# A change to a kernel

A Trainium2 kernel in Tile for eight cores. Each change is traced through the code before it is run; then its result is given, and at the end why.

## The inputs

From the reference program:

~~~python
D_MODEL = 1024
BATCH = 1
SEQ = 512
DEPTH = 1
CHUNK = 64
Q_BLOCK = 128
MEM_LEN = 256
HEAD_DIM = 64
BR_W = 512
N_BRANCH = 4
A_HEADS = BR_W // (2 * HEAD_DIM)
F_HEADS = BR_W // HEAD_DIM
CONV_W = BR_W
CONV_K = 31
SC_W = BR_W
SC_K = 3
IN_COLS = 3 * BR_W + (3 * BR_W + F_HEADS) + 2 * CONV_W + 3 * SC_W
X_HEADS = 4
X_HEAD_DIM = 128
X_W = X_HEADS * X_HEAD_DIM
D_FF = 2816
FFN_K = 3
EPS = 1e-6
kernel_name = "hybrid_parallel_gated_streaming_encoder"
_drawn_inputs = setup_float32
def setup_float32(seed: int = 0) -> dict:
    key = jax.random.key(0)
    ks = iter(jax.random.split(key, 48))
    L, D = DEPTH, D_MODEL
    def nrm(shape, scale):
        return jax.random.normal(next(ks), shape, jnp.float32) * scale
    def gain(shape):
        return 1.0 + nrm(shape, 0.05)
    return {
        "x": nrm((BATCH, SEQ, D), 1.0),
        "mem": nrm((BATCH, MEM_LEN, D), 1.0),
        "norm_mix_pre": gain((L, D)),
        "norm_mix_post": gain((L, D)),
        "w_in": nrm((L, D, IN_COLS), D ** -0.5),
        "b_fgt": 2.0 + nrm((L, F_HEADS), 0.1),
        "lam_q1": nrm((L, HEAD_DIM), 0.1),
        "lam_k1": nrm((L, HEAD_DIM), 0.1),
        "lam_q2": nrm((L, HEAD_DIM), 0.1),
        "lam_k2": nrm((L, HEAD_DIM), 0.1),
        "diff_norm": gain((L, 2 * HEAD_DIM)),
        "b_glu": nrm((L, 2 * CONV_W), 0.02),
        "conv_dw": nrm((L, CONV_K, CONV_W), CONV_K ** -0.5),
        "conv_dw_b": nrm((L, CONV_W), 0.02),
        "conv_ln_g": gain((L, CONV_W)),
        "conv_ln_b": nrm((L, CONV_W), 0.02),
        "sc_w": nrm((L, SC_K, SC_W), SC_K ** -0.5),
        "w_branch": nrm((L, N_BRANCH, BR_W, D), BR_W ** -0.5),
        "w_gate": nrm((L, D, N_BRANCH * D), D ** -0.5),
        "b_gate": nrm((L, N_BRANCH * D), 0.02),
        "w_out": nrm((L, D, D), D ** -0.5),
        "norm_x_pre": gain((L, D)),
        "norm_x_post": gain((L, D)),
        "norm_mem": gain((L, D)),
        "w_xq": nrm((L, D, X_W), D ** -0.5),
        "w_xkv": nrm((L, D, 2 * X_W), D ** -0.5),
        "w_xo": nrm((L, X_W, D), X_W ** -0.5),
        "norm_ffn_pre": gain((L, D)),
        "norm_ffn_post": gain((L, D)),
        "w_up": nrm((L, D, 2 * D_FF), D ** -0.5),
        "ffn_dw": nrm((L, FFN_K, 2 * D_FF), FFN_K ** -0.5),
        "ffn_dw_b": nrm((L, 2 * D_FF), 0.02),
        "w_down": nrm((L, D_FF, D), D_FF ** -0.5),
    }
def setup_float32(seed=0):
    import zlib
    import numpy as np
    out = dict(_drawn_inputs(seed))
    spreads = {}
    factors = {'b_fgt': 40.664,
     'lam_q1': 200.0,
     'lam_k2': 200.0,
     'b_glu': 7.569,
     'conv_dw_b': 4.499,
     'conv_ln_g': 2.99,
     'conv_ln_b': 8.0,
     'b_gate': 8.0,
     'ffn_dw_b': 4.171,
     'diff_norm': 3.879,
     'lam_k1': 8.0}
    for name, (base, spread) in spreads.items():
        noise = np.random.default_rng([zlib.crc32(name.encode()), seed]).standard_normal(out[name].shape)
        drawn = base * np.exp(spread * noise) if base else spread * noise
        out[name] = __import__('jax').numpy.asarray(drawn.astype(out[name].dtype))
    for name, factor in factors.items():
        out[name] = (out[name] * factor).astype(out[name].dtype)
    return out
def setup_inputs():
    return {k: jnp.asarray(v).astype(jnp.bfloat16) for k, v in setup_float32(0).items()}
~~~

## The kernel

This version passes the check below. Parts that the changes do not touch are left out, as marked.

~~~python
from concourse import mybir
import concourse.bass as bass
from concourse.libnrt import PhysicalAddress, logical_to_physical_core_id, get_dma_mask_from_physical
BF = mybir.dt.bfloat16
F32 = mybir.dt.float32
A = mybir.AluOpType
ACTF = mybir.ActivationFunctionType
AX = mybir.AxisListType
G = [list(range(8))]
EPS = 1e-6
SH = ("core_a", "core_b", "hbm")
def input_shard_spec():
    return {
        "w_branch": (None, None, None, SH),
        "w_xkv": (None, None, SH),
        "w_down": (None, SH, None),
        "conv_dw": (None, None, SH),
        "conv_dw_b": (None, SH),
        "conv_ln_g": (None, SH),
        "conv_ln_b": (None, SH),
        "sc_w": (None, None, SH),
    }
def kernel(tc, ins, outs):
    nc = tc.nc
    V, S, P, T, SY = nc.vector, nc.scalar, nc.gpsimd, nc.tensor, nc.sync
# ... lines 26 to 33 left out
    def after(i, j):
        tc.add_manual_dep(i.ins, j.ins.name, dep_sync, reason="pace")
    def order(i, j):
        tc.add_manual_dep(i.ins, j.ins.name, dep_order, reason="order")
    class Holder:
        def __init__(self, ins):
            self.ins = ins
    class Pinned:
        def __init__(self, eng):
            self.eng, self.last = eng, None
        def __getattr__(self, name):
            f = getattr(self.eng, name)
            def call(*a, **kw):
                i = f(*a, **kw)
                if self.last is not None:
                    order(i, self.last)
                self.last = i
                return i
            return call
    V, S, T, P = Pinned(nc.vector), Pinned(nc.scalar), Pinned(nc.tensor), Pinned(nc.gpsimd)
    ppid = nc.gpsimd.partition_id()
    from contextlib import ExitStack
    with ExitStack() as es:
        C = es.enter_context(tc.sbuf_pool(name="c", bufs=1))
        W = es.enter_context(tc.sbuf_pool(name="w", bufs=1))
        K = es.enter_context(tc.sbuf_pool(name="k", bufs=1))
        R = es.enter_context(tc.sbuf_pool(name="r", bufs=2))
        PM = es.enter_context(tc.psum_pool(name="pm", bufs=2))
        PA = es.enter_context(tc.psum_pool(name="pa", bufs=3))
        PT = es.enter_context(tc.psum_pool(name="pt", bufs=2))
        PS = es.enter_context(tc.psum_pool(name="ps", bufs=1))
        def mm(shape=(128, 512), dt=F32):
            return PM.tile(list(shape), dt, tag="mm", name="mm")
        def sc_(shape=(128, 512), dt=F32):
            return PA.tile(list(shape), dt, tag="sc", name="sc")
        def tp(shape=(128, 1024), dt=BF):
            return PT.tile(list(shape), dt, tag="tp", name="tp")
        def sm(shape=(128, 512), dt=F32):
            return PS.tile(list(shape), dt, tag="sm", name="sm")
        warm = C.tile([128, 512], BF, name="warm")
        V.memset(warm[:], 0.0)
        ident = C.tile([128, 128], BF, name="ident")
        P.memset(ident[:], 1.0)
        P.affine_select(out=ident[:], in_=ident[:], pattern=[[-1, 128]], compare_op=A.is_equal, fill=0.0, base=0, channel_multiplier=1)
        epsc = C.tile([128, 1], F32, name="epsc")
        V.memset(epsc[:], EPS)
        prow = C.tile([8, 128], BF, name="prow")
        V.memset(prow[:], 0.0)
        prow2 = C.tile([24, 128], BF, name="prow2")
        V.memset(prow2[:], 0.0)
        prow3 = C.tile([24, 128], BF, name="prow3")
        stall = K.tile([128, 8, 8], F32, name="stall")
        csall = K.tile([128, 8, 2, 256], BF, name="csall")
        afall = K.tile([128, 8, 512], BF, name="afall")
        xkvall = K.tile([128, 8, 256], BF, name="xkvall")
        mixT = K.tile([128, 8, 64], BF, name="mixT")
        hfall = [K.tile([128, 4, 8, 64], BF, name="hfall%d" % i) for i in range(2)]
        rsb = K.tile([128, 4, 2, 512], BF, name="rsb")
        cc = es.enter_context(tc.collective(
            replica_groups=G, sems=16,
            shared_outs=[stall[:], csall[:], afall[:], xkvall[:], mixT[:], hfall[0][:], hfall[1][:], rsb[:]]))
        def send(sem, dst, src, acq, **kw):
            inc = cc.remote_dma_broadcast_einops(dst, src, remote_sem=cc.sems[sem], **kw)
            t = cc.last_trigger
            t_ins = getattr(t, "ins", t)
            if P.last is not None:
                tc.add_manual_dep(t_ins, P.last.ins.name, dep_order, reason="order")
            P.last = t if hasattr(t, "ins") else Holder(t)
            cc.wait_inc(cc.sems[sem], inc, acquire=[acq])
            return t
        xs = W.tile([128, 4, 1024], BF, name="xs", tag="w3")
        prow1 = C.tile([8, 128], BF, name="prow1")
        nc.scalar.dma_start(out=prow1[:], in_=ins["norm_mix_pre"][0].rearrange("(k p) -> k p", p=128))
        for t in range(4):
            SY.dma_start(out=xs[:, t, :], in_=x[t * 128:(t + 1) * 128, :])
        wqkv = W.tile([128, 8, 386], BF, name="wqkv", tag="w1")
        w_in_r = w_in.rearrange("(k p) c -> p k c", p=128)
        base = (spid // 4) * 1536 + (spid % 4) * 128
        def load_qkv(i):
            SY.dma_start(out=wqkv[:, :, i * 128:(i + 1) * 128], in_=w_in_r[:, :, bass.ds(base + i * 512, 128)])
        load_qkv(2)
        SY.dma_start(out=wqkv[:, :, 384:386], in_=w_in_r[:, :, bass.ds((spid % 4) * 2 + 3072, 2)])
        load_qkv(0)
        load_qkv(1)
        bft = C.tile([128, 2], BF, name="bft")
        SY.dma_start(out=bft[:], in_=ins["b_fgt"][:, bass.ds((spid % 4) * 2, 2)].to_broadcast([128, 2]))
        crow = C.tile([48, 64], BF, name="crow")
        SY.dma_start(out=crow[32:34, :], in_=ins["b_glu"][0].rearrange("(u c) -> u c", u=2)[:, bass.ds(spid * 64, 64)])
        wcs = W.tile([128, 8, 5, 64], BF, name="wcs")
        def load_cs(i):
            SY.dma_start(out=wcs[:, :, i, :], in_=w_in_r[:, :, bass.ds(spid * 64 + (3080 + i * 512), 64)])
        load_cs(0)
        load_cs(1)
        SY.dma_start(out=prow[0:4, :], in_=ins["b_gate"][0].rearrange("(n c) -> n c", n=4)[:, bass.ds(spid * 128, 128)])
        for i in range(2, 5):
            load_cs(i)
        wg = W.tile([128, 8, 4, 128], BF, name="wg", tag="w2")
        wg_r = w_gate.rearrange("(k p) c -> p k c", p=128)
        pace, wxq_lds = [], []
        for n in range(4):
            pace.append(SY.dma_start(out=wg[:, :, n, :], in_=wg_r[:, :, bass.ds(spid * 128 + n * 1024, 128)]))
        ms = K.tile([128, 2, 1024], BF, name="ms")
        pace.append(SY.dma_start(out=ms[:], in_=mem.rearrange("(t p) d -> p t d", p=128)))
        wxkv = W.tile([128, 8, 128], BF, name="wxkv")
        pace.append(SY.dma_start(out=wxkv[:], in_=ins["w_xkv"][0].rearrange("(k p) c -> p k c", p=128)))
        wbr = ins["w_branch"][0]
        wb = W.tile([128, 2, 4, 128], BF, name="wb")
        wbcs = W.tile([128, 8, 128], BF, name="wbcs")
        for n in range(2):
            pace.append(SY.dma_start(out=wb[:, n, :, :], in_=wbr[n].rearrange("(k p) c -> p k c", p=128)))
        for n in range(2):
            pace.append(SY.dma_start(out=wbcs[n * 64:(n + 1) * 64, :, :], in_=wbr[2 + n].rearrange("(k p) c -> p k c", p=64)))
        wo = W.tile([128, 8, 1024], BF, name="wo")
        wo_r = ins["w_out"][0].rearrange("(k p) c -> p k c", p=128)
        for k in range(4):
            (pace if k < 3 else wxq_lds).append(SY.dma_start(out=wo[:, 2 * k:2 * k + 2, :], in_=wo_r[:, 2 * k:2 * k + 2, :]))
        xo_ = K.tile([128, 512], BF, name="xo_")
        for h in range(2):
            SY.dma_start(out=xo_[h * 64:(h + 1) * 64, :], in_=x[bass.ds(spid * 64, 64), h * 512:(h + 1) * 512])
        gb = {}
        for n in ("norm_mix_post", "norm_x_post", "norm_ffn_post"):
            gb[n] = C.tile([128, 512], BF, name="g_" + n)
            for h in range(2):
                SY.dma_start(out=gb[n][h * 64:(h + 1) * 64, :], in_=ins[n][:, h * 512:(h + 1) * 512].to_broadcast([64, 512]))
        wxq = W.tile([128, 8, 512], BF, name="wxq")
        wxq_r = ins["w_xq"][0].rearrange("(k p) c -> p k c", p=128)
        for k in range(2):
            wxq_lds.append(SY.dma_start(out=wxq[:, 4 * k:4 * k + 4], in_=wxq_r[:, 4 * k:4 * k + 4]))
        mask2 = C.tile([128, 2, 128], BF, name="mask2")
        V.memset(mask2[:], 0.0)
        V.memset(mask2[0:64, 0, 64:128], -1e30)
        P.affine_select(out=mask2[:, 1, :], in_=mask2[:, 1, :], pattern=[[-1, 128]], compare_op=A.is_ge, fill=-1e30, base=0, channel_multiplier=1)
        vm2 = C.tile([128, 2, 2, 128], BF, name="vm2")
# ... lines 167 to 169 left out
        ftab = C.tile([128, 2], F32, name="ftab")
        V.memset(ftab[:, 0:1], 0.0)
        V.memset(ftab[:, 1:2], 1.0)
        tri = C.tile([128, 512], F16, name="tri")
        P.memset(tri[:], 1.0)
        P.affine_select(out=tri[:, 0:128], in_=tri[:, 0:128], pattern=[[1, 128]], compare_op=A.is_ge, fill=0.0, base=0, channel_multiplier=-1)
        mhalf = C.tile([128, 4], F32, name="mhalf")
        P.memset(mhalf[:], -0.5)
        onef = C.tile([1, 128], F32, name="onef")
        P.memset(onef[:], 1.0)
        ones1k = C.tile([128, 128], F32, name="ones1k")
        P.memset(ones1k[:], 1.0 / 1024)
        P.dma_start(out=crow[0:31, :], in_=ins["conv_dw"][0])
        P.dma_start(out=crow[31:32, :], in_=ins["conv_dw_b"][:])
        P.dma_start(out=crow[34:35, :], in_=ins["conv_ln_g"][:])
        P.dma_start(out=crow[35:36, :], in_=ins["conv_ln_b"][:])
        P.dma_start(out=crow[36:39, :], in_=ins["sc_w"][0])
        lamt = C.tile([1, 4, 64], BF, name="lamt")
        for i, n in enumerate(("lam_q1", "lam_k1", "lam_q2", "lam_k2")):
            P.dma_start(out=lamt[:, i, :], in_=ins[n][:])
        P.dma_start(out=prow[4:5, :], in_=ins["diff_norm"][:])
        zt = [K.tile([128, 514], BF, name="z%d" % i) for i in range(4)]
        for z in zt:
            P.memset(z[:, 0:2], 0.0)
        vgrp = ppid // 4
        mask = C.tile([128, 128], BF, name="mask")
        P.tensor_copy(mask[:].unsqueeze(1), mask2[:, bass.ds(vgrp, 1), :])
        isF = C.tile([128, 1], F32, name="isF")
        P.tensor_copy(isF[:], ftab[:, bass.ds(vgrp, 1)])
        vm = C.tile([128, 2, 128], BF, name="vm")
        P.tensor_copy(vm[:].unsqueeze(1), vm2[:, bass.ds(vgrp, 1), :, :])
        def keep_warm(n):
            pw = tp((128, 512), F32)
            for _ in range(n):
                T.matmul(pw[:], lhsT=warm[:, 0:128], rhs=warm[:], start=True, stop=True)
        def keep_warm_m(n):
            pw = sc_()
            for _ in range(n):
                T.matmul(pw[:], lhsT=warm[:, 0:128], rhs=warm[:], start=True, stop=True)
        def to_rank0(sems, dst, src):
            ps = [slice(a, a + 32) for a in (0, 64, 32, 96)]
            for arm in tc.SwitchCoreId([mybir.EngineType.Pool]):
                r = arm.logical % 8
                nid = arm.node_id_4
                phys = [logical_to_physical_core_id(arm.logical - r + q, nid, trn_type="TRN2") for q in range(8)]
                to = PhysicalAddress.from_phys(phys[0], node_id=nid)
                masks = [get_dma_mask_from_physical(q, phys[0]) for q in phys]
                for p, s, f in zip(ps, sems, src):
                    cc.remote_dma(dst[p, r], f[p], remote_sem=cc.sems[s], pid=to.pnc, routing_id=to.rid, dma_engine_mask=masks[r])
                if r == 0:
                    for p, s in zip(ps, sems):
                        cc.wait_inc(cc.sems[s], sum(bin(m).count("1") for m in masks), acquire=[dst[p]])
            return ps
        pw = mm()
        for _ in range(11):
            T.matmul(pw[:], lhsT=warm[:, 0:128], rhs=warm[:], start=True, stop=True)
        ss = C.tile([128, 4], F32, name="ss")
        rs = C.tile([128, 4], F32, name="rs")
        hT = W.tile([128, 8, 512], BF, name="hT", tag="w4")
        xn = K.tile([128, 4, 1024], BF, name="xn", tag="b1")
        qT = K.tile([128, 512], BF, name="qT")
        kT = K.tile([128, 512], BF, name="kT")
        v0 = K.tile([128, 4, 128], BF, name="v0")
        v1 = K.tile([128, 4, 128], BF, name="v1")
        fg = K.tile([128, 4, 2], F32, name="fg")
        gmix = C.tile([128, 8], F32, name="gmix")
        def rstd(dst, src, **kw):
            S.activation(dst, src, ACTF.Ln, bias=epsc[:], **kw)
            return S.activation(dst, dst, ACTF.Exp, scale=-0.5)
        def tt(t):
            return slice(t * 128, (t + 1) * 128)
        def square(t):
            sqj = R.tile([128, 1024], BF, name="sqj", tag="st%d" % (t % 2))
            if t % 2 == 0:
                S.activation(sqj[:], xs[:, t, :], ACTF.Square, accum_out=ss[:, t:t + 1])
            else:
                V.tensor_tensor_reduce(sqj[:], xs[:, t, :], xs[:, t, :], 1.0, 0.0, A.mult, A.add, ss[:, t:t + 1])
        def scale(t):
            rstd(rs[:, t:t + 1], ss[:, t:t + 1], scale=1.0 / 1024)
        def xnorm(t):
            V.tensor_scalar(xn[:, t, :], xs[:, t, :], rs[:, t:t + 1], None, A.mult)
        pts_ = {}
        def turn(t):
            pts_[t] = ab = [tp([128, 5, 128]), mm([128, 3, 128], BF)]
            for k in range(8):
                T.transpose(ab[k // 5][:, k % 5, :], xn[:, t, k * 128:(k + 1) * 128], ident[:])
        def evict(t):
            a, b = pts_[t]
            V.tensor_tensor(hT[:, 0:5, tt(t)], a[:], gmix[:, 0:5].unsqueeze(2).to_broadcast([128, 5, 128]), A.mult)
            for k in range(5, 8):
                S.activation(hT[:, k, tt(t)], b[:, k - 5, :], ACTF.Copy, scale=gmix[:, k:k + 1])
        pvs = {}
        def vproj(t):
            bb = t % 2
            if bb == 0:
                pvs[t // 2] = (sm, sc_)[t // 2]([128, 2, 130])
            for k in range(8):
                T.matmul(pvs[t // 2][:, bb, :], lhsT=hT[:, k, tt(t)], rhs=wqkv[:, k, 256:386], start=(k == 0), stop=(k == 7))
        def fget(b):
            V.tensor_copy(fg[:, 2 * b:2 * b + 2, :], pvs[b][:, :, 128:130])
        def vevict(b):
            V.tensor_tensor(v0[:, 2 * b:2 * b + 2, :], pvs[b][:, :, 0:128], vm[:, 0:1, :].to_broadcast([128, 2, 128]), A.mult)
            V.tensor_tensor(v1[:, 2 * b:2 * b + 2, :], pvs[b][:, :, 0:128], vm[:, 1:2, :].to_broadcast([128, 2, 128]), A.mult)
        pqk = [sc_(), sc_()]
        def qk(i, t0, t1):
            cols = slice(t0 * 128, t1 * 128)
            for k in range(8):
                T.matmul(pqk[i][:, cols], lhsT=wqkv[:, k, i * 128:(i + 1) * 128], rhs=hT[:, k, cols], start=(k == 0), stop=(k == 7),
                         skip_group_check=True)
        identf = C.tile([128, 128], F32, name="identf")
        V.tensor_copy(identf[:], ident[:])
        pairs = C.tile([128, 64], F32, name="pairs")
        V.tensor_tensor(pairs[:], identf[:, 0:64], identf[:, 64:128], A.add)
        pair = C.tile([128, 2, 64], F32, name="pair")
        V.tensor_scalar(pair[:], pairs[:].unsqueeze(1).to_broadcast([128, 2, 64]), 1.0 / 1024, None, A.mult)
        square(0)
        square(1)
# ... lines 287 to 289 left out
        turn(0)
        pp1 = mm([128, 8], BF)
        T.transpose(pp1[:, 0:8], prow1[:], ident[0:8, 0:8])
        square(3)
# ... lines 294 to 313 left out
        isA = C.tile([128, 1], F32, name="isA")
        V.tensor_scalar(isA[:], isF[:], -1.0, 1.0, A.mult, A.add)
        isF8 = C.tile([128, 1], F32, name="isF8")
        V.tensor_scalar(isF8[:], isF[:], -8.0, None, A.mult)
        expo = C.tile([128, 1], F32, name="expo")
        V.tensor_scalar(expo[:], isA[:], -0.5, None, A.mult)
        qk(0, 0, 4)
        f1 = C.tile([128, 4, 2], F32, name="f1")
        V.tensor_tensor(f1[:], fg[:], bft[:].unsqueeze(1).to_broadcast([128, 4, 2]), A.add)
        fa = C.tile([128, 4, 2], F32, name="fa")
        V.scalar_tensor_tensor(fa[:], f1[:], -1.0, f1[:], A.mult, A.max)
        fe = C.tile([128, 4, 2], F32, name="fe")
        S.activation(fe[:], fa[:], ACTF.Exp, scale=-1.0)
        fl = C.tile([128, 4, 2], F32, name="fl")
        lnop = S.activation(fl[:], fe[:], ACTF.Ln, bias=1.0)
        V.tensor_scalar(f1[:], f1[:], 0.0, None, A.min)
        V.tensor_tensor(f1[:], f1[:], fl[:], A.subtract)
        fhl = C.tile([128, 4, 2], F16, name="fhl")
        V.tensor_scalar(fhl[:], f1[:], isF8[:], 60000.0, A.mult, A.min)
        S.copy(qT[:], pqk[0][:])
        lp = C.tile([1, 2, 64], F32, name="lp")
        V.tensor_tensor(lp[:], lamt[:].rearrange("p (a b) c -> p a b c", b=2)[:, :, 0, :],
                        lamt[:].rearrange("p (a b) c -> p a b c", b=2)[:, :, 1, :], A.mult)
        lsum = C.tile([1, 2], F32, name="lsum")
        V.tensor_reduce(lsum[:], lp[:], AX.X, A.add)
        lex = C.tile([1, 2], F32, name="lex")
# ... lines 340 to 342 left out
        nlam = C.tile([1, 1], F32, name="nlam")
        V.tensor_tensor(nlam[:], lex[:, 1:2], lex[:, 0:1], A.subtract)
        V.tensor_scalar(nlam[:], nlam[:], -0.2, None, A.add)
        cb = K.tile([128, 2, 512], F32, name="cb")
        pcb = [mm(), mm()]
        for h in range(2):
            ps = pcb[h]
            for b in range(4):
                T.matmul(ps[:, b * 128:512], lhsT=fhl[:, b, h:h + 1].to_broadcast([128, 128]),
                         rhs=tri[:, 0:512 - b * 128], start=(b == 0), stop=(b == 3), skip_group_check=True)
        V.tensor_copy(kT[:], pqk[1][:])
        S.activation(C.tile([128, 1], F32, name="dtanh")[:], epsc[:], ACTF.Tanh)
        S.copy(cb[:, 0, :], pcb[0][:])
        S.copy(cb[:, 1, :], pcb[1][:])
        afT = K.tile([128, 512], BF, name="afT")
        sct, pet, rst, avt, ybt = {}, {}, {}, {}, {}
        def a_scores(i):
            L = 128 * (i + 1)
            if i == 0:
                sct[8] = [sc_(), sc_()]
            if i < 2:
                sct[i] = sc = [t[:, i * 128:i * 128 + L] for t in sct[8]]
            else:
                sct[i] = sc = [sc_(), sc_()]
            for c in range(2):
                T.matmul(sc[c][:, 0:L], lhsT=qT[c * 64:(c + 1) * 64, i * 128:(i + 1) * 128], rhs=kT[c * 64:(c + 1) * 64, 0:L],
                         start=True, stop=False, skip_group_check=True)
            for c in range(2):
                T.matmul(sc[c][:, L - 128:L], lhsT=ident[:], rhs=mask[:], start=False, stop=True, skip_group_check=True)
        def a_exp(i):
            L = 128 * (i + 1)
            rst[i] = rsum = C.tile([128, 2], F32, name="rsum%d" % i)
            nmx = C.tile([128, 2], F32, name="nmx%d" % i)
            pet[i] = pe = R.tile([128, 2, 512], BF, name="pe")
            for c in range(2):
                st = R.tile([128, 512], F32, name="st%d" % c)
                V.tensor_tensor_reduce(st[:, 0:L], sct[i][c][:, 0:L], cb[:, c, 0:L], -0.125, 3e38, A.add, A.min, nmx[:, c:c + 1])
                S.activation(pe[:, c, 0:L], st[:, 0:L], ACTF.Exp, bias=nmx[:, c:c + 1], scale=-1.0, accum_out=rsum[:, c:c + 1])
        ptst = {}
        def a_turn(i):
            for c in range(2):
                ptp = tp([128, 4, 128])
                for j in range(i + 1):
                    T.transpose(ptp[:, j, :], pet[i][:, c, j * 128:(j + 1) * 128], ident[:])
                ptst[i, c] = pts = R.tile([128, 4, 128], BF, name="pts%d" % c)
                if c == 0:
                    V.tensor_copy(pts[:, 0:i + 1, :], ptp[:, 0:i + 1, :])
                else:
                    S.copy(pts[:, 0:i + 1, :], ptp[:, 0:i + 1, :])
        def a_values(i):
            avt[i] = av = (sc_ if i == 3 else sm)([128, 2, 128])
            for c in range(2):
                vv = (v0, v1)[c]
                for j in range(i + 1):
                    T.matmul(av[:, c, :], lhsT=ptst[i, c][:, j, :], rhs=vv[:, j, :], start=(j == 0), stop=(j == i))
        def a_norm(i):
            rsum, av = rst[i], avt[i]
            V.reciprocal(rsum[:], rsum[:])
            V.tensor_tensor(rsum[:, 1:2], rsum[:, 1:2], coef[:], A.mult)
            ya = C.tile([128, 128], F32, name="ya%d" % i)
            V.tensor_scalar(ya[:], av[:, 0, :], rsum[:, 0:1], None, A.mult)
            V.scalar_tensor_tensor(ya[:], av[:, 1, :], rsum[:, 1:2], ya[:], A.mult, A.add)
            ysq = C.tile([128, 128], F32, name="ysq%d" % i)
            yss = C.tile([128, 1], F32, name="yss%d" % i)
            V.tensor_tensor_reduce(ysq[:], ya[:], ya[:], 1.0 / 128, EPS, A.mult, A.add, yss[:])
            P.tensor_tensor(yss[:], yss[:], expo[:], A.pow)
            return ya, yss
        def a_scale(i, ya, yss):
            ybt[i] = yb = C.tile([128, 128], BF, name="yb%d" % i)
            P.tensor_scalar(yb[:], ya[:], yss[:], None, A.mult)
        def a_out(i):
            yt = tp([128, 128])
            T.transpose(yt[:], ybt[i][:], ident[:])
            S.activation(afT[:, i * 128:(i + 1) * 128], yt[:], ACTF.Copy, scale=geff[:])
        psg = mm([128, 2, 256])
        def c_in(i, ks=range(8)):
            for k in ks:
                for th in range(2):
                    T.matmul(psg[th * 64:(th + 1) * 64, i, :], lhsT=wcs[:, k, i, :], rhs=hT[:, k, th * 256:(th + 1) * 256],
                             start=(k == 0), stop=(k == 7), tile_position=(0, th * 64))
# ... lines 423 to 427 left out
        coeft = C.tile([128, 2], F32, name="coeft")
        V.memset(coeft[:], 1.0)
        V.tensor_copy(coeft[:, 0:1], lps[:])
        coef = C.tile([128, 1], F32, name="coef")
# ... lines 432 to 435 left out
        ccol = C.tile([128, 39], F32, name="ccol")
        V.tensor_copy(ccol[:], ccp[:, 0:39])
        chalf = C.tile([128, 39], F32, name="chalf")
        V.tensor_scalar(chalf[:], ccol[:], 0.5, None, A.mult)
        cw = C.tile([128, 16], BF, name="cw")
# ... lines 441 to 443 left out
        id2 = C.tile([128, 64], BF, name="id2")
        V.tensor_copy(id2[:], pairs[:])
        dw2 = C.tile([128, 16, 64], BF, name="dw2")
        P.tensor_tensor(dw2[:], id2[:].unsqueeze(1).to_broadcast([128, 16, 64]), cw[:].unsqueeze(2).to_broadcast([128, 16, 64]), A.mult)
        cbias = C.tile([128, 1], F32, name="cbias")
        P.memset(cbias[64:128, :], 0.0)
        V.tensor_copy(cbias[0:64, :], ccol[0:64, 31:32])
        id2x = C.tile([128, 65], BF, name="id2x")
# ... lines 452 to 458 left out
        pcol = C.tile([128, 5], F32, name="pcol")
        V.tensor_copy(pcol[:], pp2[:, 0:5])
        bgh = C.tile([128, 4], F32, name="bgh")
        V.tensor_scalar(bgh[:], pcol[:, 0:4], 0.5, None, A.mult)
        geff = C.tile([128, 1], F32, name="geff")
# ... lines 464 to 466 left out
        glu = K.tile([128, 256], BF, name="glu")
# ... lines 468 to 470 left out
        u2 = K.tile([128, 542], BF, name="u2")
# ... lines 472 to 478 left out
        w2 = K.tile([128, 258], BF, name="w2")
# ... lines 480 to 491 left out
        for row, c0, w, o in ((0, 256, 64, 0), (1, 320, 32, 0), (1, 320, 32, 64)):
# ... lines 493 to 496 left out
        def s_in(i):
            if i == 2:
                pss[0] = mm([128, 2, 256])
            if i == 4:
                pss[1] = mm([128, 256])
            dst = pss[1][:] if i == 4 else pss[0][:, i - 2, :]
            for k in range(8):
                for th in range(2):
                    T.matmul(dst[th * 64:(th + 1) * 64, :], lhsT=wcs[:, k, i, :], rhs=hT[:, k, th * 256:(th + 1) * 256],
                             start=(k == 0), stop=(k == 7), tile_position=(0, th * 64))
# ... lines 507 to 511 left out
        def c_dw(m0):
            for m in range(m0, m0 + 8):
                a = m % 2
                T.matmul(pc[a * 64:(a + 1) * 64, :], lhsT=dw2[:, m, :], rhs=u2[:, 2 * m:2 * m + 512],
                         start=(m < 2), stop=(m >= 14), tile_position=(0, a * 64))
# ... lines 517 to 523 left out
        ycT = K.tile([128, 512], BF, name="ycT")
# ... lines 525 to 534 left out
        ysqc = K.tile([128, 4, 64], F32, name="ysqc")
        S.activation(ysqc[:], pyc[:, :, 0:64], ACTF.Square)
        yv = K.tile([128, 4, 64], F32, name="yv")
        S.copy(yv[:], pyc[:, :, 0:64])
        y2 = a_norm(2)
        stm = C.tile([128, 2, 4], F32, name="stm")
# ... lines 541 to 546 left out
        sxb = K.tile([128, 2, 256], BF, name="sxb")
# ... lines 548 to 550 left out
        gate = K.tile([128, 4, 512], BF, name="gate")
        pgs = {}
        def g_mm(n, h):
            if h == 0:
                pgs[n] = sc_()
            for k in range(h * 4, h * 4 + 4):
                T.matmul(pgs[n][:], lhsT=wg[:, k, n, :], rhs=hT[:, k, :], start=(k == 0), stop=(k == 7))
        def g_ev(n):
            S.activation(gate[:, n, :], pgs[n][:], ACTF.Tanh, bias=bgh[:, n:n + 1], scale=0.5)
            V.tensor_scalar(gate[:, n, :], gate[:, n, :], 0.5, 0.5, A.mult, A.add)
# ... lines 561 to 568 left out
        stt = C.tile([128, 2, 4], F32, name="stt")
        V.tensor_reduce(stt[:].rearrange("p a b -> p (a b)"), stall[:].rearrange("p r s -> p s r"), AX.X, A.add)
        V.tensor_scalar(stt[:], stt[:], 1.0 / 512, None, A.mult)
        var = C.tile([128, 4], F32, name="var")
# ... lines 573 to 579 left out
        yS = K.tile([128, 256], BF, name="yS")
# ... lines 581 to 586 left out
        mss = C.tile([128, 2], F32, name="mss")
        mT = K.tile([128, 8, 256], BF, name="mT")
        for t in range(2):
            sqj = R.tile([128, 1024], BF, name="sqj", tag="st%d" % (t % 2))
            S.activation(sqj[:], ms[:, t, :], ACTF.Square, accum_out=mss[:, t:t + 1])
        yn = K.tile([128, 4, 64], BF, name="yn")
# ... lines 593 to 599 left out
        dd = K.tile([128, 256], BF, name="dd")
        V.tensor_scalar(dd[:], pyn[:].rearrange("p a t -> p (a t)"), chalf[:, 34:35], chalf[:, 35:36], A.mult, A.add)
        tc_ = K.tile([128, 256], BF, name="tc_")
        ctanh = S.activation(tc_[:], dd[:], ACTF.Tanh)
        yC = K.tile([128, 256], BF, name="yC")
# ... lines 605 to 615 left out
        ncol = C.tile([128, 24], F32, name="ncol")
# ... lines 617 to 625 left out
        mix = K.tile([128, 512], BF, name="mix")
        prods = [R.tile([128, 512], BF, name="prc%d" % n, tag=t) for n, t in enumerate(("pe", "pe", "pts0", "pts0"))]
# ... lines 628 to 658 left out
        fcol = C.tile([128, 24], F32, name="fcol")
# ... lines 660 to 663 left out
        xkvm = K.tile([128, 256], BF, name="xkvm")
        xkv_op = S.copy(xkvm[:], px[:])
        send(4, xkvall[:], xkvm[:], xkvall[:], repeat="R p f -> S p R f")
        wxo = W.tile([128, 4, 1024], BF, name="wxo", tag="w3")
# ... lines 668 to 671 left out
        wd = W.tile([128, 3, 1024], BF, name="wd", tag="w1")
        wdn = ins["w_down"][0]
        pace.append(SY.dma_start(out=wd[:, 0:2, :], in_=wdn[0:256].rearrange("(k p) c -> p k c", p=128)))
        pace.append(SY.dma_start(out=wd[0:96, 2, :], in_=wdn[256:352]))
        wu = W.tile([128, 8, 2, 352], BF, name="wu", tag="w4")
# ... lines 677 to 683 left out
        wuA = W.tile([128, 8, 128], BF, name="wuA", tag="wb")
        wuB = W.tile([128, 8, 64], BF, name="wuB", tag="wbcs")
# ... lines 686 to 688 left out
        s16 = C.tile([128, 16], F32, name="s16")
        V.tensor_reduce(s16[:], identf[:].rearrange("p (r j) -> p j r", j=16), AX.X, A.add)
        sel = C.tile([128, 4, 64], BF, name="sel")
        V.memset(sel[:], 0.0)
        for m in range(4):
            V.tensor_copy(sel[:, m, m * 16:(m + 1) * 16], s16[:])
        pairf = pair[:].rearrange("p a c -> p (a c)")
        def gain_b(c0):
            return ncol[:, c0:c0 + 8].rearrange("p (h j) -> p j h", h=2).unsqueeze(3).to_broadcast([128, 4, 2, 64])
        def diag(nm, *rs_):
            d = C.tile([128, 128], BF, name="dg" + nm)
            V.tensor_scalar(d[:], ident[:], rs_[0], rs_[1] if len(rs_) > 1 else None, A.mult, A.mult) if len(rs_) > 1 else V.tensor_scalar(d[:], ident[:], rs_[0], None, A.mult)
            return d
        def turn_add(pt, src, d, first, last):
            for j in range(4):
                T.matmul(pt[:, j], lhsT=src[:, j * 128:(j + 1) * 128], rhs=d[:], start=first and j == 0, stop=last, skip_group_check=True)
        sqs = R.tile([128, 512], BF, name="sqs", tag="pts1")
        def sumsq(src, nm):
            s1 = C.tile([128, 1], F32, name="ns1" + nm)
            S.activation(sqs[:], src, ACTF.Square, accum_out=s1[:])
            return s1
        def hs(c):
            return slice(c * 256, (c + 1) * 256)
        py = [mm([128, 256]), sc_([128, 256])]
        for c in range(2):
            for k in range(8):
                for h in range(2):
                    T.matmul(py[c][h * 64:(h + 1) * 64, :], lhsT=mixT[:, k, :], rhs=wo[:, k, h * 512 + c * 256:h * 512 + c * 256 + 256],
                             start=(k == 0), stop=(k == 7), tile_position=(0, h * 64))
        s1a = C.tile([128, 2], F32, name="s1a")
        yga = K.tile([128, 512], BF, name="yga")
        for c in range(2):
            S.activation(sqs[:, hs(c)], py[c][:], ACTF.Square, accum_out=s1a[:, c:c + 1])
            V.tensor_tensor(yga[:, hs(c)], py[c][:], gb["norm_mix_post"][:, hs(c)], A.mult)
        pta = tp([128, 4, 128], F32)
        turn_add(pta, xo_, ident, True, False)
        p1a = sm([128, 1])
        for c in range(2):
            T.matmul(p1a[:], lhsT=pairf, rhs=s1a[:, c:c + 1], start=(c == 0), stop=(c == 1))
        r1a = C.tile([128, 1], F32, name="r1a")
        rstd(r1a[:], p1a[:])
        d1a = diag("a", r1a[:])
        turn_add(pta, yga, d1a, False, True)
        hxT = K.tile([128, 2, 4, 64], BF, name="hxT")
        for h in range(2):
            V.tensor_tensor(hxT[:, h], pta[:].rearrange("p j (h t) -> p h j t", h=2)[:, h],
                            ncol[:, 8 + h * 4:12 + h * 4].unsqueeze(2).to_broadcast([128, 4, 64]), A.mult)
        x1b = K.tile([128, 512], BF, name="x1b")
        V.scalar_tensor_tensor(x1b[:], yga[:], r1a[:], xo_[:], A.mult, A.add)
        sq2 = R.tile([128, 512], BF, name="sq2", tag="pts1")
        s1b = C.tile([128, 1], F32, name="s1b")
        V.tensor_tensor_reduce(sq2[:], x1b[:], x1b[:], 1.0, 0.0, A.mult, A.add, s1b[:])
        xv = K.tile([128, 2, 512], BF, name="xv")
        def xv_turn(mb):
            pt = sc_([128, 4, 128], BF)
            for h in range(4):
                T.transpose(pt[:, h, :], xkvall[:, 4 + h, mb * 128:(mb + 1) * 128], ident[:])
            S.copy(xv[:, mb, :], pt[:].rearrange("p h c -> p (h c)"))
        xv_turn(0)
        xv_turn(1)
        pq = mm([128, 4, 64])
        for kh in range(2):
            for h in range(4):
                for k in range(kh * 4, kh * 4 + 4):
                    T.matmul(pq[:, h, :], lhsT=wxq[:, k, h * 128:(h + 1) * 128], rhs=hxT[:, kh, k % 4, :],
                             start=(k == 0 and h == 0), stop=(k == 7), skip_group_check=True)
        xq = K.tile([128, 4, 64], BF, name="xq")
        S.mul(xq[:], pq[:], 128.0 ** -0.5)
        psx = [mm([128, 256]), sc_([128, 256])]
        for hp in range(2):
            for e in range(2):
                T.matmul(psx[hp][e * 64:(e + 1) * 64, :], lhsT=xq[:, hp * 2 + e, :], rhs=xkvall[:, hp * 2 + e, :],
                         start=True, stop=True, tile_position=(0, e * 64))
        p1b = sm([128, 1])
        T.matmul(p1b[:], lhsT=pairf, rhs=s1b[:], start=True, stop=True)
        xnm = C.tile([128, 2], F32, name="xnm")
        for hp in range(2):
            V.tensor_reduce(xnm[:, hp:hp + 1], psx[hp][:], AX.X, A.max, negate=True)
        r2 = C.tile([128, 1], F32, name="r2")
        rstd(r2[:], p1b[:])
        V.tensor_scalar(xnm[:], xnm[:], r2[:], None, A.mult)
        m1 = C.tile([128, 2], F32, name="m1")
        V.tensor_scalar(m1[:, 0:1], p1b[:], EPS, None, A.add)
        V.tensor_scalar(m1[:, 1:2], p1b[:], -1.0, None, A.mult)
        keep_warm_m(5)
        xp = K.tile([128, 2, 256], BF, name="xp")
        xsum = C.tile([128, 2], F32, name="xsum")
        for hp in range(2):
            S.activation(xp[:, hp, :], psx[hp][:], ACTF.Exp, bias=xnm[:, hp:hp + 1], scale=r2[:], accum_out=xsum[:, hp:hp + 1])
        xpT = K.tile([128, 2, 2, 128], BF, name="xpT")
        dx, ptx = [], []
        for hp in range(2):
            V.reciprocal(xsum[:, hp:hp + 1], xsum[:, hp:hp + 1])
            dx.append(diag("x%d" % hp, xsum[:, hp:hp + 1]))
        for hp in range(2):
            ptx.append(tp([128, 2, 128], F32))
            for mb in range(2):
                T.matmul(ptx[hp][:, mb, :], lhsT=xp[:, hp, mb * 128:(mb + 1) * 128], rhs=dx[hp][:], start=True, stop=True)
        S.copy(xpT[:, 0], ptx[0][:])
        V.tensor_copy(xpT[:, 1], ptx[1][:])
        x1 = K.tile([128, 512], F32, name="x1", tag="cb")
        V.scalar_tensor_tensor(x1[:], yga[:], r1a[:], xo_[:], A.mult, A.add)
        keep_warm_m(1)
        pox = mm([128, 4, 64])
        for h in range(4):
            for mb in range(2):
                T.matmul(pox[:, h, :], lhsT=xv[:, mb, h * 128:(h + 1) * 128], rhs=xpT[:, h // 2, mb, (h % 2) * 64:(h % 2) * 64 + 64],
                         start=(mb == 0), stop=(mb == 1))
        oxT = K.tile([128, 4, 64], BF, name="oxT")
        S.copy(oxT[:], pox[:])
        pxo = [sc_([128, 256]), sc_([128, 256])]
        for c in range(2):
            for k in range(4):
                for h in range(2):
                    T.matmul(pxo[c][h * 64:(h + 1) * 64, :], lhsT=oxT[:, k, :], rhs=wxo[:, k, h * 512 + c * 256:h * 512 + c * 256 + 256],
                             start=(k == 0), stop=(k == 3), tile_position=(0, h * 64))
        sa = C.tile([128, 2], F32, name="sa")
        sbc = C.tile([128, 2, 2], F32, name="sbc")
        ygc = K.tile([128, 512], BF, name="ygc")
        sq2 = R.tile([128, 512], BF, name="sq2", tag="pts1")
        def yg_(c):
            V.tensor_tensor(ygc[:, hs(c)], pxo[c][:], gb["norm_x_post"][:, hs(c)], A.mult)
        def dot_(c):
            V.tensor_tensor_reduce(sq2[:, hs(c)], ygc[:, hs(c)], x1b[:, hs(c)], 2.0, 0.0, A.mult, A.add, sbc[:, 0, c:c + 1])
        for c in range(2):
            S.activation(sqs[:, hs(c)], pxo[c][:], ACTF.Square, accum_out=sa[:, c:c + 1])
        yg_(0)
        yg_(1)
        dot_(0)
        dot_(1)
        for c in range(2):
            S.activation(sqs[:, hs(c)], ygc[:, hs(c)], ACTF.Square, accum_out=sbc[:, 1, c:c + 1])
        p1c = sm([128, 1])
        for c in range(2):
            T.matmul(p1c[:], lhsT=pairf, rhs=sa[:, c:c + 1], start=(c == 0), stop=(c == 1))
        r1c = C.tile([128, 1], F32, name="r1c")
        S.activation(r1c[:], p1c[:], ACTF.Ln, bias=epsc[:])
        S.activation(r1c[:], r1c[:], ACTF.Exp, scale=-0.5)
        bc = mm([128, 2, 2])
        T.matmul(bc[:], lhsT=pairf, rhs=sbc[:], start=True, stop=True)
        bcs = C.tile([128, 2], F32, name="bcs")
        V.tensor_reduce(bcs[:], bc[:], AX.X, A.add)
        keep_warm_m(3)
        msq = C.tile([128, 1], F32, name="msq")
        V.scalar_tensor_tensor(msq[:], bcs[:, 1:2], r1c[:], bcs[:, 0:1], A.mult, A.add)
        V.scalar_tensor_tensor(msq[:], msq[:], r1c[:], m1[:, 1:2], A.mult, A.max)
        x2b = K.tile([128, 512], BF, name="x2b")
        V.scalar_tensor_tensor(x2b[:], ygc[:], r1c[:], x1b[:], A.mult, A.add)
        r2c = C.tile([128, 1], F32, name="r2c")
# ... lines 838 to 840 left out
        ptd = tp([128, 4, 128], F32)
        turn_add(ptd, x2b, d2, True, True)
        hfn = K.tile([128, 8, 64], BF, name="hfn")
        for h in range(2):
            V.tensor_tensor(hfn[:, h * 4:h * 4 + 4, :], ptd[:].rearrange("p j (h t) -> p h j t", h=2)[:, h],
                            ncol[:, 16 + h * 4:20 + h * 4].unsqueeze(2).to_broadcast([128, 4, 64]), A.mult)
            send((6, 10)[h], hfall[h][:], hfn[:, h * 4:h * 4 + 4], hfall[h][:], repeat="R p k t -> S p k R t")
        keep_warm_m(7)
        x2 = K.tile([128, 512], F32, name="x2", tag="gate")
        V.scalar_tensor_tensor(x2[:], ygc[:], r1c[:], x1[:], A.mult, A.add)
        junk = C.tile([128, 1], F32, name="junk")
        S.activation(junk[:], epsc[:], ACTF.Silu)
        act = K.tile([128, 3, 512], BF, name="act")
        zB = K.tile([128, 258], BF, name="zB", tag="w2")
        V.memset(zB[0:64, 0:2], 0.0)
        def hf_(k):
            return hfall[k // 4][:, k % 4].rearrange("p r t -> p (r t)")
        def taps(u, z, n, c0, bias, ps):
            S.activation(u[:], ps, ACTF.Identity, bias=fcol[:, bias:bias + 1], scale=fcol[:, c0 + 2:c0 + 3])
            V.scalar_tensor_tensor(u[:], z[:, 1:1 + n], fcol[:, c0 + 1:c0 + 2], u[:], A.mult, A.add)
            V.scalar_tensor_tensor(u[:], z[:, 0:n], fcol[:, c0:c0 + 1], u[:], A.mult, A.add)
        def perm(o, s):
            return o.rearrange("p (m s j) -> p s m j", s=8, m=4)[:, s]
        def tok(t, n):
            return t.rearrange("p (s m j) -> p s m j", s=n, m=4)
        psA, psB = sc_(), mm([128, 258])
        for kh in range(2):
            for k in range(kh * 4, kh * 4 + 4):
                T.matmul(psA[:], lhsT=wuA[:, k], rhs=hf_(k), start=(k == 0), stop=(k == 7))
            for k in range(kh * 4, kh * 4 + 4):
                T.matmul(psB[0:64, 2:258], lhsT=wuB[:, k], rhs=hf_(k)[:, 0:256], start=(k == 0), stop=(k == 7), tile_position=(0, 0))
                T.matmul(psB[64:128, :], lhsT=wuB[:, k], rhs=hf_(k)[:, 254:512], start=(k == 0), stop=(k == 7), tile_position=(0, 64))
        zA = zt[0]
        uA = R.tile([128, 512], BF, name="uA", tag="pe")
        S.copy(zA[:, 2:514], psA[:])
        taps(uA, zA, 512, 6, 20, psA[:])
        uB = R.tile([128, 256], BF, name="uB", tag="pts0")
# ... lines 878 to 880 left out
        sgA = R.tile([128, 512], BF, name="sgA", tag="pts1")
        S.activation(sgA[64:128, :], uA[0:64, :], ACTF.Silu)
        V.tensor_tensor(perm(act[0:64, 2, :], slice(0, 8)), tok(sgA[64:128, :], 8), tok(uA[64:128, :], 8), A.mult)
        sgB = K.tile([128, 256], BF, name="sgB", tag="glu")
        for g in range(2):
            S.activation(sgB[g * 64 + 32:g * 64 + 64, :], uB[g * 64:g * 64 + 32, :], ACTF.Silu)
        for g in range(2):
            V.tensor_tensor(perm(act[64:96, 2, :], slice(g * 4, g * 4 + 4)), tok(sgB[g * 64 + 32:g * 64 + 64, :], 4), tok(uB[g * 64 + 32:g * 64 + 64, :], 4), A.mult)
        for kt in range(2):
            uu = []
            pu = [sc_(), mm()]
            for gv in range(2):
                for k in range(8):
                    T.matmul(pu[gv][:], lhsT=wu[:, k, gv, kt * 128:kt * 128 + 128], rhs=hf_(k), start=(k == 0), stop=(k == 7))
            for gv in range(2):
                z = zt[((kt + 1) % 2) * 2 + gv]
                u = R.tile([128, 512], BF, name="u%d" % gv, tag=("pe", "pts0")[gv])
                S.copy(z[:, 2:514], pu[gv][:])
                taps(u, z, 512, gv * 9 + kt * 3, 18 + gv * 3 + kt, pu[gv][:])
                uu.append(u)
            sg = R.tile([128, 512], BF, name="sg", tag="pts1")
            S.activation(sg[:], uu[0][:], ACTF.Silu)
            V.tensor_tensor(perm(act[:, kt, :], slice(0, 8)), tok(sg[:], 8), tok(uu[1][:], 8), A.mult)
        S.preload_act_table_set("natural_log_exp_and_others")
        dn = K.tile([128, 4, 2, 512], BF, name="dn", tag="b1")
        def tpf():
            return tp((128, 512), F32)
        pd = {}
        hm = [(h, m) for m in range(4) for h in range(2)]
        pool = dict(zip(hm, (tpf, tpf, sm, sc_, mm, sc_, mm, sc_)))
        def down(h, m):
            pd[h, m] = pool[h, m]()
            for kt, w in ((2, 96), (0, 128)):
                T.matmul(pd[h, m][:], lhsT=act[0:w, kt, m * 128:(m + 1) * 128], rhs=wd[0:w, kt, h * 512:(h + 1) * 512], start=(kt == 2), stop=False)
        for h, m in hm[:7]:
            down(h, m)
        for h, m in hm:
            if (h, m) == hm[4]:
                down(*hm[7])
            T.matmul(pd[h, m][:], lhsT=act[:, 1, m * 128:(m + 1) * 128], rhs=wd[:, 1, h * 512:(h + 1) * 512], start=False, stop=True)
            if h == 0:
                S.copy(dn[:, m, h, :], pd[h, m][:])
            else:
                V.tensor_copy(dn[:, m, h, :], pd[h, m][:])
                if m in (0, 1, 2, 3):
                    a, b = {0: (0, 1), 1: (1, 2), 2: (2, 3), 3: (3, 4)}[m]
                    send((7, 13, 14, 15)[m], rsb[:, a:b], dn[:, a:b], rsb[:, a:b], rearrange="R (S j) m h c -> S (R j) m h c", sizes={"S": 8})
        outv = out[0].rearrange("(r t) (h c) -> h t r c", r=8, h=2)
        fins = []
        for g in range(2):
            pf = [(mm, sc_)[g]([128, 256]) for _ in range(2)]
            for m in (2 * g, 2 * g + 1):
                for c in range(2):
                    for h in range(2):
                        T.matmul(pf[c][h * 64:(h + 1) * 64, :], lhsT=sel[:, m, :], rhs=rsb[:, m, h, c * 256:(c + 1) * 256],
                                 start=(m == 2 * g), stop=(m == 2 * g + 1), tile_position=(0, h * 64))
            s1e = C.tile([128, 2], F32, name="s1e%d" % g)
            yge = K.tile([128, 512], F32, name="yge%d" % g, tag=("ms", "mT")[g])
            def yg_e(c):
                V.tensor_tensor(yge[:, hs(c)], pf[c][:], gb["norm_ffn_post"][:, hs(c)], A.mult)
            S.activation(sqs[:, hs(0)], pf[0][:], ACTF.Square, accum_out=s1e[:, 0:1])
            S.activation(sqs[:, hs(1)], pf[1][:], ACTF.Square, accum_out=s1e[:, 1:2])
            yg_e(0)
            yg_e(1)
            p1e = (sm, tp)[g]([128, 1], F32)
            for c in range(2):
                T.matmul(p1e[:], lhsT=pairf, rhs=s1e[:, c:c + 1], start=(c == 0), stop=(c == 1))
            r1e = C.tile([128, 1], F32, name="r1e%d" % g)
            rstd(r1e[:], p1e[:])
            fin = K.tile([128, 512], BF, name="fin%d" % g)
            V.scalar_tensor_tensor(fin[:], yge[:], r1e[:], x2[:], A.mult, A.add)
            fins.append(fin)
        for q, p in enumerate(to_rank0((8, 9, 11, 12), afall[:], [fins[0][:], fins[0][:], fins[1][:], fins[1][:]])):
            (SY, nc.scalar)[q % 2].dma_start(out=outv[q % 2, (q // 2) * 32:(q // 2) * 32 + 32], in_=afall[p])
~~~

## The check

Each version is built for the chip and then run in the instruction-level simulator with its race detector on. The run must end, and the outputs must be finite and agree with the reference within bounds. A version can fail by a data race, a semaphore race, a deadlock, NaN or inf, wrong values, a read of memory that it has not written, or a refusal by the build. The simulator fills memory that was never written with NaN and refuses most reads of bytes that still belong to an earlier tile. Tile gives a tile its slot at its first write; tiles of one tag take their slots in the order in which the code first writes them, while other ready work may be reordered; a deadlock over slots is found when the kernel is built.

## Change 1, to the kernel above

~~~diff
--- before.py
+++ after.py
@@ -206,20 +206,18 @@
             pw = sc_()
             for _ in range(n):
                 T.matmul(pw[:], lhsT=warm[:, 0:128], rhs=warm[:], start=True, stop=True)
-        def to_rank0(sems, dst, src):
-            ps = [slice(a, a + 32) for a in (0, 64, 32, 96)]
+        def to_rank0(sems, dst, src, ps):
             for arm in tc.SwitchCoreId([mybir.EngineType.Pool]):
                 r = arm.logical % 8
                 nid = arm.node_id_4
                 phys = [logical_to_physical_core_id(arm.logical - r + q, nid, trn_type="TRN2") for q in range(8)]
                 to = PhysicalAddress.from_phys(phys[0], node_id=nid)
                 masks = [get_dma_mask_from_physical(q, phys[0]) for q in phys]
-                for p, s, f in zip(ps, sems, src):
-                    cc.remote_dma(dst[p, r], f[p], remote_sem=cc.sems[s], pid=to.pnc, routing_id=to.rid, dma_engine_mask=masks[r])
+                for p, s in zip(ps, sems):
+                    cc.remote_dma(dst[p, r], src[p], remote_sem=cc.sems[s], pid=to.pnc, routing_id=to.rid, dma_engine_mask=masks[r])
                 if r == 0:
                     for p, s in zip(ps, sems):
                         cc.wait_inc(cc.sems[s], sum(bin(m).count("1") for m in masks), acquire=[dst[p]])
-            return ps
         pw = mm()
         for _ in range(11):
             T.matmul(pw[:], lhsT=warm[:, 0:128], rhs=warm[:], start=True, stop=True)
@@ -856,9 +854,13 @@
         def hf_(k):
             return hfall[k // 4][:, k % 4].rearrange("p r t -> p (r t)")
         def taps(u, z, n, c0, bias, ps):
+            t1 = R.tile([128, 512], BF, name="t1", tag="st0")
+            t2 = R.tile([128, 512], BF, name="t2", tag="st1")
+            V.tensor_scalar(t1[:, 0:n], z[:, 1:1 + n], fcol[:, c0 + 1:c0 + 2], None, A.mult)
+            V.tensor_scalar(t2[:, 0:n], z[:, 0:n], fcol[:, c0:c0 + 1], None, A.mult)
             S.activation(u[:], ps, ACTF.Identity, bias=fcol[:, bias:bias + 1], scale=fcol[:, c0 + 2:c0 + 3])
-            V.scalar_tensor_tensor(u[:], z[:, 1:1 + n], fcol[:, c0 + 1:c0 + 2], u[:], A.mult, A.add)
-            V.scalar_tensor_tensor(u[:], z[:, 0:n], fcol[:, c0:c0 + 1], u[:], A.mult, A.add)
+            V.tensor_tensor(t1[:, 0:n], t1[:, 0:n], t2[:, 0:n], A.add)
+            V.tensor_tensor(u[:], u[:], t1[:, 0:n], A.add)
         def perm(o, s):
             return o.rearrange("p (m s j) -> p s m j", s=8, m=4)[:, s]
         def tok(t, n):
@@ -926,29 +928,24 @@
                     a, b = {0: (0, 1), 1: (1, 2), 2: (2, 3), 3: (3, 4)}[m]
                     send((7, 13, 14, 15)[m], rsb[:, a:b], dn[:, a:b], rsb[:, a:b], rearrange="R (S j) m h c -> S (R j) m h c", sizes={"S": 8})
         outv = out[0].rearrange("(r t) (h c) -> h t r c", r=8, h=2)
-        fins = []
         for g in range(2):
-            pf = [(mm, sc_)[g]([128, 256]) for _ in range(2)]
+            pf = (mm, sc_)[g]()
             for m in (2 * g, 2 * g + 1):
-                for c in range(2):
-                    for h in range(2):
-                        T.matmul(pf[c][h * 64:(h + 1) * 64, :], lhsT=sel[:, m, :], rhs=rsb[:, m, h, c * 256:(c + 1) * 256],
-                                 start=(m == 2 * g), stop=(m == 2 * g + 1), tile_position=(0, h * 64))
-            s1e = C.tile([128, 2], F32, name="s1e%d" % g)
+                for h in range(2):
+                    T.matmul(pf[h * 64:(h + 1) * 64, :], lhsT=sel[:, m, :], rhs=rsb[:, m, h, :],
+                             start=(m == 2 * g), stop=(m == 2 * g + 1), tile_position=(0, h * 64))
+            s1e = C.tile([128, 1], F32, name="s1e%d" % g)
+            S.activation(sqs[:], pf[:], ACTF.Square, accum_out=s1e[:])
             yge = K.tile([128, 512], F32, name="yge%d" % g, tag=("ms", "mT")[g])
-            def yg_e(c):
-                V.tensor_tensor(yge[:, hs(c)], pf[c][:], gb["norm_ffn_post"][:, hs(c)], A.mult)
-            S.activation(sqs[:, hs(0)], pf[0][:], ACTF.Square, accum_out=s1e[:, 0:1])
-            S.activation(sqs[:, hs(1)], pf[1][:], ACTF.Square, accum_out=s1e[:, 1:2])
-            yg_e(0)
-            yg_e(1)
+            V.tensor_tensor(yge[:], pf[:], gb["norm_ffn_post"][:], A.mult)
             p1e = (sm, tp)[g]([128, 1], F32)
-            for c in range(2):
-                T.matmul(p1e[:], lhsT=pairf, rhs=s1e[:, c:c + 1], start=(c == 0), stop=(c == 1))
+            T.matmul(p1e[:], lhsT=pairf, rhs=s1e[:], start=True, stop=True)
             r1e = C.tile([128, 1], F32, name="r1e%d" % g)
             rstd(r1e[:], p1e[:])
             fin = K.tile([128, 512], BF, name="fin%d" % g)
-            V.scalar_tensor_tensor(fin[:], yge[:], r1e[:], x2[:], A.mult, A.add)
-            fins.append(fin)
-        for q, p in enumerate(to_rank0((8, 9, 11, 12), afall[:], [fins[0][:], fins[0][:], fins[1][:], fins[1][:]])):
-            (SY, nc.scalar)[q % 2].dma_start(out=outv[q % 2, (q // 2) * 32:(q // 2) * 32 + 32], in_=afall[p])
+            V.scalar_tensor_tensor(fin[:, 0:384], yge[:, 0:384], r1e[:], x2[:, 0:384], A.mult, A.add)
+            P.scalar_tensor_tensor(fin[:, 384:512], yge[:, 384:512], r1e[:], x2[:, 384:512], A.mult, A.add)
+            ps = [slice(a + g * 32, a + g * 32 + 32) for a in (0, 64)]
+            to_rank0((8 + g * 3, 9 + g * 3), afall[:], fin[:], ps)
+            for q, p in enumerate(ps):
+                (SY, nc.scalar)[q].dma_start(out=outv[q, g * 32:g * 32 + 32], in_=afall[p])
~~~

### Trace

1. Hunks in order.
- `to_rank0` takes `ps` as an argument and one `src` AP instead of a list. It touches `afall` on rank 0 and the semaphores passed in.
- `taps` gains `t1` and `t2` in `R` under tags `st0` and `st1`. Two fused Vector operations become four Vector operations.
- The tail uses one `pf` of [128,512] per `g` (`mm` for 0, `sc` for 1), an `s1e` of [128,1] and one `p1e` matmul. It splits `fin` between Vector (columns 0:384) and Pool (384:512), and calls `to_rank0` and issues the output DMAs inside the loop.

2. Do the new arguments reproduce the old pairing of slices, semaphores and sources? The old lists were ps = 0:32, 64:96, 32:64, 96:128, sems 8, 9, 11, 12, sources fin0, fin0, fin1, fin1.
- For g=0, `a + g * 32` gives 0:32 and 64:96, with sems (8, 9) and source fin0.
- For g=1, the slices are 32:64 and 96:128, with sems (11, 12) and fin1.

The output lines use `outv[q, g * 32:g * 32 + 32]`. The old form had q=0..3 mapping to halves 0,1,0,1 and rows 0,0,32,32. The four transfers are the same. The wait count, `sum(bin(m).count("1") for m in masks)`, is still eight senders' masks, once per semaphore. No semaphore receives two batches, so a semaphore race has no place to arise here.

3. Could the earlier block write rank 0's `afall` before rank 0 has finished its earlier reads of it? A sender's fin0 needs `rsb[:, 0]` and `rsb[:, 1]` from every rank, rank 0 included. Rank 0's `dn` comes from `act`, from `hfall`, from x2b and ultimately from `mixT`. The code that reads `afall` is in left-out lines, but by its position it feeds the mix, which must be exchanged before `py` can be formed on any rank. The old fin0 transfer rested on the same arrival of rank 0's data. The g=1 writes land on partitions 32:64 and 96:128, while the g=0 output DMAs read 0:32 and 64:96, so no bytes overlap.

4. Can two Pool blocks hang? On rank 0 the first block waits on sems 8 and 9 for all eight fin0 pieces. Each fin0 needs only the m=0 and m=1 exchanges, and all four `send` calls on Pool precede the tail. Rank 0 may then hold its own Pool part of fin1 behind that wait. No other rank's fin0 needs rank 0's fin1, and nothing else consumes fin1 except the second transfer. Other ranks do not execute the `r == 0` wait.

The g=0 DMA from `nc.scalar` may likewise hold rank 0's ACT queue until sem 9 is satisfied, delaying `S.activation(sqs[:], pf[:], ...)` for g=1. That is delay without a cycle. The second block on rank 0 then waits for eight fin1 pieces, which all ranks produce once m=2 and m=3 arrive.

5. Slots for `t1` and `t2`. Tags `st0` and `st1` were sized by `st`, [128,512] F32 = 2048 bytes, and by `sqj`, 1024 bf16 = 2048 bytes. `t1` is 1024 bytes, so there is no growth. Earlier holders (`square`, `a_exp`, the `ms` squares) have all finished their reads before the FFN data can exist.

With two buffers, the visible uses are uA, then kt=0 gv 0 and 1, then kt=1 gv 0 and 1; the uB call is probably in lines 878 to 880. The third `t1` needs the first released. Its last reader is `V.tensor_tensor(u[:], u[:], t1[:, 0:n], A.add)`, which comes earlier in the pinned Vector order. A middle trip, kt=0 gv=1, reuses the slot likewise. The slot wait therefore always points backwards.

6. Reads in `taps`. `t1` reads `z[:, 1:1 + n]`, whose columns 2:514 were written by `S.copy` just before and whose columns 0:2 were cleared by `P.memset(z[:, 0:2], 0.0)`. For n=512, columns 0 to 512 are covered. The Vector operations need only S.copy, which precedes the activation on ACT, so moving them ahead of `S.activation(u[:], ...)` makes no circular wait.

The value is z1·c1 + z0·c0 added to u: the same sum as before with two or three more bf16 roundings. That is a relative change near 2^-8 per term and is averaged out by the `w_down` contraction. `t1` in place on the add has output equal to input element for element. The uB call's arguments are not printed, but its old operations already required z slices of n columns to match `u[:]`.

7. PSUM in the tail. `pf` is 512 fp32 = 2048 bytes, exactly one bank. Two column tiles write 0:64 and 64:128. For m=2g, h=0 starts and clears quadrants 0 and 1; h=1 starts and clears quadrants 2 and 3. For m=2g+1 both accumulate and stop. The Trainium skill, on PSUM, says that a first matmul clears its bank only on the quadrants it writes and that groups in different quadrants are independent. The second start therefore cannot erase the first sum. These are column tiles of the same full row group (K=128), not different row tiles.

ACT and Vector both read `pf` afterwards. The Trainium skill's PSUM page makes simultaneous reads of a bank a collision, and Tile serialises two engines on the same bank of a tensor, so that is ordered.

The slots: `mm` now needs one buffer instead of two at g=0, and `sc` one instead of two at g=1, so demand falls.

8. `s1e` of [128,1] is written in full by the 512-column `accum_out`, and `T.matmul(p1e[:], lhsT=pairf, rhs=s1e[:], start=True, stop=True)` contracts over the same 128 partitions. The previous pair of matmuls summed two halves; now one accumulator holds both. `sqs[:]` is a [128,512] tile, so the shape fits. Rows that `sel` leaves zero give a sum of 0, and EPS keeps the logarithm finite.

9. Pool's new instruction: `P.scalar_tensor_tensor(fin[:, 384:512], yge[:, 384:512], r1e[:], x2[:, 384:512], A.mult, A.add)`. All operands are in SBUF; nothing is in PSUM, which Pool may not touch. All start at partition 0. `r1e` is a [128,1] F32 scalar, and the output is bf16 from F32, as in `P.tensor_scalar(yb[:], ya[:], yss[:], None, A.mult)`. Whether this opcode is accepted on Pool, the Trainium skill does not say; mult and add are ordinary elementwise operations there.

Columns 0:384 and 384:512 tile the 512 without overlap, so all of `fin` is written.

10. Does the transfer see Pool's columns? `src[p]` reads `fin[p]` over all 512 columns, issued from Pool after Pool's own write. Issue order alone would not suffice, since the DMA could read while the Q7 cores still write. Tile tracks this read-after-write on `fin` and emits the wait, as it does for Vector's part. The read is an ordinary tile operand of `cc.remote_dma`, so the dependency is visible.

11. Weighing. No fault that is certain was found. The riskiest new access is the Pool write of `fin[:, 384:512]` followed by the remote transfer's read, closed by `cc.remote_dma(dst[p, r], src[p], ...)` naming `fin[p]` as its source. What remains open is the Pool opcode being refused and, less so, the two-block wait structure. The forecast is a pass.

Verdict before the run: it passes the check (chance of passing: 82 in 100).

### Result

The version was refused by the build.

~~~text
ValueError: I-1503: Engine Pool is invalid for TensorScalarPtr instruction. Must be DVE. A scalar_tensor_tensor runs only on the Vector engine (DVE), and the compiler refuses the program. Use nc.vector.scalar_tensor_tensor
~~~

## Trying a fix

The message I-1503 refuses an instruction named TensorScalarPtr on engine Pool and says that `scalar_tensor_tensor` runs only on the Vector engine. The only printed call of it on Pool is the added `P.scalar_tensor_tensor(fin[:, 384:512], ...)`: `P` pins the order of `nc.gpsimd` and forwards the call to it. Steps 9 and 11 left acceptance open rather than finding it refused. The line multiplies `yge` by the per-partition `r1e` and adds `x2`, and it is traced for both values of `g`. A repair must give Pool the same 128 columns through operations it accepts. Printed Pool lines already use `P.tensor_scalar` with a [128,1] F32 scalar and `P.tensor_tensor`. Moving the columns back to Vector would build too, but would undo the split. All other printed `scalar_tensor_tensor` calls use `V`.

~~~diff
--- before.py
+++ after.py
@@ -945,5 +945,6 @@
             fin = K.tile([128, 512], BF, name="fin%d" % g)
             V.scalar_tensor_tensor(fin[:, 0:384], yge[:, 0:384], r1e[:], x2[:, 0:384], A.mult, A.add)
-            P.scalar_tensor_tensor(fin[:, 384:512], yge[:, 384:512], r1e[:], x2[:, 384:512], A.mult, A.add)
+            P.tensor_scalar(yge[:, 384:512], yge[:, 384:512], r1e[:], None, A.mult)
+            P.tensor_tensor(fin[:, 384:512], yge[:, 384:512], x2[:, 384:512], A.add)
             ps = [slice(a + g * 32, a + g * 32 + 32) for a in (0, 64)]
             to_rank0((8 + g * 3, 9 + g * 3), afall[:], fin[:], ps)
~~~

Both replacement forms occur on Pool in printed code, so the opcode refusal should go. The product stays F32 in `yge`, whose columns 384:512 have no other later reader, and each Q7 core reads back only its own partitions. No tile or semaphore is added. The remaining risk is a fault that the early refusal hid, above all in the two `SwitchCoreId` blocks with their transfers into `afall`, or in the slots of `t1` and `t2`. A pass is the likelier result. Chance of passing: 80 in 100.

The patched version passed the check.

The run confirms that Pool accepts the `P.tensor_scalar` and `P.tensor_tensor` pair and that the rest of change 1 passes with it; the patched version was not run on a chip. The patch cures the fault and keeps the split at column 384. It gives up the single fused Pool instruction for two, with the product written back to `yge` in F32. No other printed call needs the same mend.

## Why change 1 failed

The deciding rule comes from the message: an instruction form can be tied to one engine, whatever its shapes, operand memories and ALU operations. Before the change this could not arise, since `fin` was computed whole by one call on `V`. The passing line `P.tensor_scalar(yb[:], ya[:], yss[:], None, A.mult)` shows that a pointer scalar as such was not what Pool refused.

The trace in hindsight. Step 9 failed. It left the opcode's acceptance open, then leaned on "mult and add are ordinary elementwise operations there", as if legal ALU operations made a legal instruction. Its comparison, `P.tensor_scalar(yb[:], ya[:], yss[:], None, A.mult)`, is a different instruction with one tensor input. The printed kernel gave a hint, not proof: every `scalar_tensor_tensor` printed in it is on `V`, while Pool's printed compute calls are `tensor_tensor`, `tensor_scalar`, `tensor_copy`, `memset` and `affine_select`. Step 11 kept the refusal as an open risk but put a data hazard first.

Step 4 is also wrong about the wait. `cc.wait_inc` holds no engine by default, so rank 0's Pool work is not kept behind it; later uses of `dst[p]` wait. This does not change the result.

To carry over. When a change moves part of an operation to another engine, check that exact instruction on that engine, not just its ALU operations and operand memories. `scalar_tensor_tensor` builds only on Vector, while Pool takes `tensor_scalar` with a [128,1] scalar followed by `tensor_tensor`.
